# Two-layer hybrid block: SSD, convolution, latent attention and gated feed-forward

A Trainium2 kernel in Tile, and a series of changes to it. Each change is traced through the code, then its result is given.

For each of two layers the kernel runs a bidirectional state-space scan, a gated convolution, a latent attention over four head pairs and a gated feed-forward, on 1152 tokens held as three chunks of 384. In `mm3`, TensorE multiplies operands split into high and low float32r parts, three products per term, into PSUM tiles from `bank`, whose tags `A`, `T` and `V` have five, two and one slots. Python generators (`ssd_states`, `conv_in`, `token_major`, `ssd_out`, `latents`, `adas`, `conv_taps`) are stepped by a schedule string and by the attention loop, which fixes the code order of their instructions. `load_w` passes weights through `ws` staging tiles into `wh` and `wl` tiles, while `adas` multiplies from its `ws` tiles directly. Tile derives waits from the accesses to a tile and gives each tag's slots out in the order of first writes.

## The inputs

The reference program's inputs, by name, type and shape:

~~~text
x_prompt: float32 [1, 128, 1024]
x_sample: float32 [1, 1024, 1024]
c: float32 [1, 1024]
cache_ckv: float32 [1, 2, 128, 128]
cache_krope: float32 [1, 2, 128, 32]
state_ssd: float32 [1, 2, 2, 4, 64, 64]
c_ctx: float32 [1024]
w_ada: float32 [2, 1024, 6144]
b_ada: float32 [2, 6144]
g_mix: float32 [2, 1024]
w_in: float32 [2, 1024, 1704]
g_q: float32 [2, 256]
w_uq: float32 [2, 256, 768]
g_kv: float32 [2, 128]
w_ukv: float32 [2, 128, 1024]
ssd_conv_w: float32 [2, 5, 512]
ssd_conv_b: float32 [2, 512]
ssd_dt_bias: float32 [2, 2, 4]
ssd_a_log: float32 [2, 2, 4]
ssd_d: float32 [2, 2, 4]
ssd_norm_g: float32 [2, 256]
cm_conv_w: float32 [2, 31, 256]
cm_conv_b: float32 [2, 256]
cm_ln_g: float32 [2, 256]
cm_ln_b: float32 [2, 256]
w_out: float32 [2, 1024, 1024]
g_ffn: float32 [2, 1024]
w_gate: float32 [2, 1024, 2816]
w_up: float32 [2, 1024, 2816]
w_down: float32 [2, 2816, 1024]
g_final: float32 [1024]
~~~

## The kernel

This version passes the check below. Parts that the changes do not touch are left out, as marked.

~~~python
from itertools import chain as chain_
import numpy as np
import concourse.bass as bass
import concourse.tile as tile
from concourse import mybir
F32 = mybir.dt.float32
F32R = mybir.dt.float32r
I32 = mybir.dt.int32
AF = mybir.ActivationFunctionType
ALU = mybir.AluOpType
AX = mybir.AxisListType
L = 2
D = 1024
KD = 8
TP = 128
TS = 1024
T = TP + TS
CH = 384
NC3 = 3
FF = 2816
NF = FF // 128
NH = 8
NPAIR = 4
SCALE = 96 ** -0.5
RSQRT_MAGIC = float(0x5F3759DF)
XP = 2
XW = TP + TS + 3 * XP
CPD = 15
CW = TP + TS + 3 * CPD
CO = CW - 2 * CPD
PAR = {}
# ... lines 32 to 36 left out
NPAR = _o
ROW = {"dtb": 0, "alog": 8, "dd": 16, "gq": 24, "gkv": 280}
NROW = 408
CST = {n: 128 * i for i, n in enumerate(("ident", "LE", "GE", "GT", "LT"))}
NCST = 5 * 128 + 2
def segs(c):
    return [(0, TP, 0), (TP, CH, 1)] if c == 0 else [(0, CH, 1)]
def build(tc, nc, ap, dbg=None):
    V, S, G, PE, Q = nc.vector, nc.scalar, nc.gpsimd, nc.tensor, nc.sync
    PSUM = bass.MemoryType.PSUM
    def pool(name, side="left", space=None, bufs=1):
        kw = {"space": space} if space is not None else {"side": side, "reuse_waits": "tile"}
        return tc.alloc_tile_pool(name=name, bufs=bufs, **kw)
    def dump(name, t):
        if dbg and name in dbg:
            Q.dma_start(ap["dbg_" + name], t)
# ... lines 53 to 58 left out
    def bank(tag):
        n = {"A": 5, "T": 2, "V": 1}[tag]
        return ps.tile([128, 512], F32, tag=tag, name="ps" + tag, bufs=n)
    def add_to(eng, out, a, b):
        eng.tensor_tensor(out, a, b, ALU.add)
    def lo_part(eng, out, x, hi):
        eng.tensor_tensor(out, x, hi.bitcast(F32), ALU.subtract)
    def copy(out, x):
        S.activation(out, x, AF.Copy)
    def load_w(src, eng=None, pool_=None, name=""):
        n = src.free_size() if not isinstance(src.free_size, int) else src.free_size
        st = wp.tile([128, 1024], F32, tag="ws", name="ws", bufs=3)
        Q.dma_start(st[:, :n], src)
        if pool_ is None:
            wh = wp.tile([128, 1024], F32R, tag="wh", name="wh", bufs=4)
            wl = wp.tile([128, 1024], F32R, tag="wl", name="wl", bufs=4)
        else:
            wh = pool_.tile([128, n], F32R, name="wh" + name)
            wl = pool_.tile([128, n], F32R, name="wl" + name)
# ... lines 78 to 80 left out
    def mm3(out, terms):
        n = len(terms)
        for i, (sh, sl, mh, ml) in enumerate(terms):
            PE.matmul(out, sh, mh, start=i == 0, stop=False)
            PE.matmul(out, sh, ml, start=False, stop=False)
            PE.matmul(out, sl, mh, start=False, stop=i == n - 1)
    def hl_tile(name, dt=F32R):
        return hl_pool.tile([128, KD * CH], dt, tag="hl", name=name, bufs=6)
    def hl_chunk(name):
        return hl_tile(name).rearrange("p (k t) -> p k t", k=KD)
    cst = const.tile([128, NCST], F32, name="cst")
    par = const.tile([128, NPAR], F32, name="par")
    rows = const.tile([128, NROW], F32, name="rows")
    rt = const.tile([128, 2, 9, 32], F32, name="rt")
    gtlt = const.tile([128, 256], F32R, name="gtlt")
    ones = const.tile([128, 128], F32, name="ones")
    cond = const.tile([128, KD, 32], F32, name="cond")
    modT = [const.tile([128, 48, 2], F32, name=f"mod{l}") for l in range(L)]
    amod = [const.tile([128, 2, KD, 2], F32, name=f"am{l}") for l in range(L)]
    cin = const.tile([128, KD, 2], F32, name="cin")
# ... lines 101 to 108 left out
    msk = cst[:, NCST - 2:NCST]
    M_in = (cst[:, CST["LE"]:CST["LE"] + 128], cst[:, CST["GE"]:CST["GE"] + 128])
    M_st = (cst[:, CST["GT"]:CST["GT"] + 128], cst[:, CST["LT"]:CST["LT"] + 128])
    M_sr = (gtlt[:, 0:128], gtlt[:, 128:256])
    def P(name, i):
        return par[:, PAR[name] + i:PAR[name] + i + 1]
    def small(w, tag, bufs=2):
        return sm.tile([128, w], F32, tag=tag, name=tag, bufs=bufs)
    def rsqrt(v, w):
        y = small(w, "ry")
        t = small(w, "rt")
        V.tensor_scalar(y.bitcast(I32), v.bitcast(I32), -0.5, RSQRT_MAGIC, ALU.mult, ALU.add)
        for _ in range(3):
            V.scalar_tensor_tensor(t, y, -0.5, y, ALU.mult, ALU.mult)
            V.tensor_mul(t, t, v)
            V.scalar_tensor_tensor(y, t, 1.5, y, ALU.add, ALU.mult)
        return y
    def spread(r, dg, tag):
        dg = dg.rearrange("p (a b) -> p a b", a=3)
        V.tensor_mul(dg, ident.unsqueeze(1).to_broadcast([128, 3, 128]),
                     r.unsqueeze(2).to_broadcast([128, 3, 128]))
        b = bank(tag)
        PE.matmul(b[:, :CH], ones, dg.rearrange("p a b -> p (a b)"), start=True, stop=True)
        return b
    KO = (0, 4, 1, 5, 2, 6, 3, 7)
    def adas(rounds, stage=None, ahead=2):
        stage = stage or wp
        steps = [(l, r, q, k) for l, r in rounds for q in range(4) for k in range(0, KD, 2)]
        loads = []
        m = None
        for n in range(len(steps) + ahead):
            if n < len(steps):
                l, r, q, k = steps[n]
                loads.append(stage.tile([128, 1024], F32, tag="ws", name="ws", bufs=ahead + 1))
                Q.dma_start(loads[-1], ap["w_ada"][l, r, q, k // 2])
            if n >= ahead:
                l, r, q, k = steps[n - ahead]
                st = loads.pop(0)
                if k == 0:
                    m = sm.tile([128, 128], F32, tag="ms", name="ms", bufs=2)
                b = bank("A")
                for kk in range(2):
                    for j in range(4):
                        o = 512 * kk + 128 * j
                        PE.matmul(b[32 * j:32 * j + 32, :128], cond[:, k + kk, :], st[:, o:o + 128],
                                  start=kk == 0, stop=kk == 1)
                if k:
                    add_to(V, m, b[:, :128], m)
                else:
                    copy(m, b[:, :128])
                if k == KD - 2:
                    ada_end(l, r, q, m)
            yield
    def ada_end(l, r, q, m):
        b = bank("T")
        PE.transpose(b[:, :128], m, ident)
        src = b[:, :128].rearrange("p (j c) -> p j c", j=4)[:, :, 0:2]
        bias = par[:, PAR["b_ada"] + 48 * l + 16 * r:PAR["b_ada"] + 48 * l + 16 * r + 16]
        bias = bias.rearrange("p (j q) -> p j q", j=4)[:, :, q].unsqueeze(2).to_broadcast([128, 4, 2])
        dst = modT[l][:, 16 * r:16 * r + 16, :].rearrange("p (j q) c -> p j q c", j=4)[:, :, q]
        V.tensor_add(dst, src, bias)
        for which, rr, base, nm in ((0, 0, 8, "g_mix"), (1, 2, 32, "g_ffn")):
            if r == rr:
                g = par[:, PAR[nm] + 8 * l:PAR[nm] + 8 * l + 8].rearrange("p (j q) -> p j q", j=2)
                g = g[:, :, q].unsqueeze(2).to_broadcast([128, 2, 2])
                V.scalar_tensor_tensor(amod[l][:, which].rearrange("p (j q) c -> p j q c", j=2)[:, :, q],
                                       modT[l][:, base:base + 8, :].rearrange("p (j q) c -> p j q c", j=2)[:, :, q],
                                       1.0, g, ALU.add, ALU.mult)
    def drain(g):
        for _ in g:
            pass
    def ntile(p, tag, bufs):
        return p.tile([128, CH], F32, tag=tag, name=tag, bufs=bufs)
    def norm_r(x, p, sqs=None):
        if sqs is None:
            acc = [ntile(p, "na", 2), ntile(p, "na", 2)]
            for k in range(KD):
                sq = acc[k] if k < 2 else ntile(p, "nq", 1)
                S.activation(sq, x[:, k, :], AF.Square)
                if k >= 2:
                    add_to(V, acc[k % 2], sq, acc[k % 2])
        else:
            sq = [sqs[:, k] for k in range(KD)]
            for k in range(KD):
                S.activation(sq[k], x[:, k, :], AF.Square)
                if 0 < k < KD - 2:
                    add_to(G, sq[0], sq[k], sq[0])
            acc = [sq[0], sq[-2], sq[-1]]
        b = bank("V")
# ... lines 198 to 203 left out
        V.reduce_sum(v, b[:, 0:3 * n].rearrange("p (t j) -> p t j", t=3), axis=AX.X)
        V.tensor_scalar(v, v, 1.0 / D, 1e-6, ALU.mult, ALU.add)
        tag, n = ("nr", 1) if sqs is None else ("nu", 2)
        rb = spread(rsqrt(v, 3), ntile(p, tag, n), "T")
        if sqs is not None:
            return rb[:, :CH]
        rs = ntile(p, "nr", 1)
        copy(rs, rb[:, :CH])
        return rs
    def norm_mod(x, c, l, which, p, rs=None):
        rs = rs or norm_r(x, p)
        sh = 0 if which == 0 else 24
        hh, hl = hl_chunk("hh"), hl_chunk("hl")
        for n, k in enumerate(KO):
            u = ntile(p, "nu", 2)
            if n % 2:
# ... lines 220 to 233 left out
    def x_pools():
        ps_ = [pool("nrm", side="right")]
        X = [None] * NC3
        for c in (2, 1, 0):
            ps_.append(pool(f"x{c}", side="right"))
            X[c] = ps_[-1].tile([128, KD, CH], F32, name=f"x{c}")
        return X, ps_
    def release(ps_):
        for p in reversed(ps_):
            p.release()
    X, xps = x_pools()
    np_ = xps[0]
    def load_gw(l):
        return [load_w(ap["w_fm"][l, 4 + m], (V, G)[m % 2]) for m in range(4)]
# ... lines 248 to 259 left out
    xs_dram = [dram.tile([128, KD, CH], F32, name=f"xsave{c}") for c in range(NC3)]
    H = [norm_mod(X[c], c, 0, 0, np_, rs if c == 0 else None) for c in range(NC3)]
    sp.release()
    for l in range(L):
        Q.dma_start(rows, ap["rows"][l].partition_broadcast(128))
        z_dram = dram.tile([128, 9, 256], F32, name=f"z{l}")
        m_dram = [{k: dram.tile([128, n, CH], F32, name=f"mixed{l}_{c}_{k}")
                   for k, n in ((0, 2), (2, 1), (3, 1), (4, 2), (6, 2))} for c in range(NC3)]
        release(xps)
        def h_terms(c, w):
            hh, hl = H[c]
            return [(w[0][:, 128 * k:128 * k + 128], w[1][:, 128 * k:128 * k + 128], hh[:, k], hl[:, k])
                    for k in KO]
        r4 = pool("r4")
        def r4t(name):
            return r4.tile([128, CW], F32, tag="r4", name=name, bufs=5)
        w0p = pool("w0p")
        NZ = 264
# ... lines 278 to 285 left out
        dtr = sm.tile([128, 2, 9, 4], F32, tag="dtr", name="dtr", bufs=1)
        dtb = rows[:, 0:8].rearrange("p (d h) -> p d h", d=2)
        for c in range(NC3):
# ... lines 289 to 295 left out
            for t in range(3 * c, 3 * c + 3):
# ... lines 297 to 301 left out
                zs = w0p.tile([128, 256], F32, tag="zs", name="zs", bufs=2)
# ... lines 303 to 306 left out
            for m in range(4):
                wx = 20 * l + 5 * m
                r2 = w0p.tile([128, CH + XP], F32, tag="xt", name="xt", bufs=2)
# ... lines 310 to 316 left out
        def tmp(w, tag, bufs, dt=F32):
            return w1p.tile([128, w], dt, tag=tag, name=tag, bufs=bufs)
        tmp(512, "mv", 3, F32R)
        tmp(512, "E", 4)
        def xcol(t):
            return 128 * t + (XP if t else 0)
        def st_(name, w=72, dt=F32):
            return w1p.tile([128, w], dt, name=name)
# ... lines 325 to 341 left out
        S.activation(ea, rows[:, 8:16], AF.Exp)
        def v4(x):
            return x.rearrange("p (d c h) -> p d c h", d=2, c=9)
        V.tensor_scalar_mul(ea, ea, -1.0)
# ... lines 346 to 360 left out
        if l == 0:
            dump("dt", dt)
        xst = w1p.tile([128, 9, 256], F32, name="xst")
        Hin = w1p.tile([128, 8, 2, 128], F32, name="Hin")
# ... lines 365 to 369 left out
        def ssd_states():
            for c in range(9):
                b0 = bank("T")
                for m in range(3):
                    PE.transpose(b0[:, 128 * m:128 * m + 128], xc[m][:, xcol(c):xcol(c) + 128], ident)
                copy(xst[:, c], b0[:, :256])
                bt = tmp(128, "bt", 3)
                copy(bt, b0[:, 256:384])
                xw = tmp(512, "of", 2).rearrange("p (d h q) -> p d h q", d=2, h=4)
                G.tensor_tensor(xw, xst[:, c].rearrange("p (h q) -> p h q", h=4).unsqueeze(1).to_broadcast([128, 2, 4, 64]),
                                v4(wd)[:, :, c, :].unsqueeze(3).to_broadcast([128, 2, 4, 64]), ALU.mult)
                b0 = bank("T")
                for g in range(2):
                    PE.matmul(b0[64 * g:64 * g + 64, :256].rearrange("p (d h q) -> p d h q", d=2, h=2),
                              bt[:, 64 * g:64 + 64 * g], xw[:, :, 2 * g:2 * g + 2, :], start=True, stop=True)
                if c == 0:
                    fin = tmp(256, "y", 2)
                    copy(fin, b0[:, :256])
                    Q.dma_start(ap["new_ssd"][l], fin)
                    yield
                    continue
                if c < 8:
                    for h in range(2):
                        V.scalar_tensor_tensor(Hin[:, c, 0, 64 * h:64 * h + 64], Hin[:, c - 1, 0, 64 * h:64 * h + 64],
                                               dtv[:, 0, c, h:h + 1], b0[:, 64 * h:64 * h + 64], ALU.mult, ALU.add)
                if c > 1:
                    copy(Hin[:, c - 2, 1], b0[:, 128:256])
                if c < 8:
                    yield
            for c in range(8, 1, -1):
                for h in range(2):
                    hs = Hin[:, c - 2, 1, 64 * h:64 * h + 64]
                    V.scalar_tensor_tensor(hs, Hin[:, c - 1, 1, 64 * h:64 * h + 64], dtv[:, 1, c, h:h + 1], hs,
                                           ALU.mult, ALU.add)
        def ssd_out():
            yz, late = [], None
            def tail():
                k, ys = late
                for j in range(2):
                    tb = bank("V")
                    for t in range(3):
                        PE.transpose(tb[:, 128 * t:128 * t + 128], ys[t][:, 128 * j:128 * j + 128], ident)
                    mo = tmp(CH, "sg", 2)
                    S.activation(mo, tb[:, :CH], AF.Copy, scale=P("ng", 2 * l + j))
                    S.dma_start(m_dram[k][4][:, j], mo)
            for c in range(9):
                o = xcol(c)
                W = [tmp(512, "E", 4).rearrange("p (h t) -> p h t", h=4) for _ in range(2)]
                for d in range(2):
                    G.tensor_tensor(W[d], M_in[d].unsqueeze(1).to_broadcast([128, 4, 128]),
                                    v4(dt)[:, d, c, :].unsqueeze(2).to_broadcast([128, 4, 128]), ALU.mult)
                add_to(V, W[0], W[1], W[0])
                W = W[0]
                gb = [bank("A"), bank("A")]
                for g in range(2):
                    PE.matmul(gb[g][:, :128], xc[2][64 * g:64 * g + 64, o:o + 128],
                              xc[3][64 * g:64 * g + 64, o:o + 128], start=True, stop=True)
                for g in range(2):
                    V.tensor_mul(W[:, 2 * g:2 * g + 2], W[:, 2 * g:2 * g + 2],
                                 gb[g][:, :128].unsqueeze(1).to_broadcast([128, 2, 128]))
                db = bank("A")
                for d in range(2):
                    for i, (dd, en) in enumerate(((dah, V), (dal, G))):
                        mv = tmp(512, "mv", 3, F32R).rearrange("p (h t) -> p h t", h=4)
                        en.tensor_tensor(mv, M_in[d].unsqueeze(1).to_broadcast([128, 4, 128]),
                                        v4(dd.bitcast(F32))[:, d, c, :].unsqueeze(2).to_broadcast([128, 4, 128]), ALU.mult)
                        PE.matmul(db, M_sr[d], mv.rearrange("p h t -> p (h t)"), start=d + i == 0, stop=d + i == 2)
                E = tmp(512, "E", 4).rearrange("p (h t) -> p h t", h=4)
                S.activation(E, db.rearrange("p (h t) -> p h t", h=4), AF.Exp)
                V.tensor_mul(E, E, W)
                if c == 8:
                    lat["ct"] = r4t("ct")
                    G.tensor_copy(lat["ct"][:, 0:1], E[:, 0, 0:1])
                if late:
                    tail()
                    late = None
                yb = bank("T")
                for h in range(4):
                    PE.matmul(yb[:, 64 * h:64 * h + 64], E[:, h], xst[:, c, 64 * h:64 * h + 64], start=True, stop=True)
                y = tmp(256, "y", 2)
                e = G if c < 5 else V
                e.tensor_tensor(y.rearrange("p (h q) -> p h q", h=4), xst[:, c].rearrange("p (h q) -> p h q", h=4),
                                dsum.unsqueeze(2).to_broadcast([128, 4, 64]), ALU.mult)
                V.tensor_add(y, y, yb[:, :256])
                if c:
                    of = tmp(512, "of", 2).rearrange("p (d h q) -> p d h q", d=2, h=4)
                    for g in range(2):
                        ob = bank("T")
                        PE.matmul(ob[:, :256], xc[3][64 * g:64 * g + 64, o:o + 128],
                                  Hin[64 * g:64 * g + 64, c - 1].rearrange("p d n -> p (d n)"), start=True, stop=True)
                        V.tensor_mul(of[:, :, 2 * g:2 * g + 2], ob[:, :256].rearrange("p (d h q) -> p d h q", d=2, h=2),
                                     v4(ex[:, 0:72])[:, :, c, 2 * g:2 * g + 2].unsqueeze(3).to_broadcast([128, 2, 2, 64]))
                    for d in range(2):
                        add_to(e, y, of[:, d].rearrange("p h q -> p (h q)"), y)
                z = tmp(256, "zr", 4)
                Q.dma_start(z, z_dram[:, c])
                V.tensor_mul(z, z, y)
                S.activation(y, z, AF.Square, accum_out=ssz[:, c:c + 1])
                yz.append(z)
                if c % 3 == 2:
                    v = small(3, "nv")
                    V.tensor_scalar(v, ssz[:, c - 2:c + 1], 1.0 / 256, 1e-6, ALU.mult, ALU.add)
                    r = rsqrt(v, 3)
                    for t in range(3):
                        V.tensor_scalar_mul(yz[t], yz[t], r[:, t:t + 1])
                    late = (c // 3, yz)
                    yz = []
                yield
            tail()
        glu = [None, None]
        def conv_in():
            for j in range(2):
                g = glu[j] = r4t(f"glu{j}")
                for a in (0, CPD + TP, CW - CPD):
                    G.memset(g[:, a:a + CPD], 0.0)
                gw = [load_w(ap["w_fm"][l, 2 * j + i]) for i in range(2)]
                for c in range(NC3):
                    pa, pb = bank("A"), bank("A")
                    mm3(pa[:, :CH], h_terms(c, gw[0]))
                    mm3(pb[:, :CH], h_terms(c, gw[1]))
                    sg = tmp(CH, "sg", 2)
                    S.activation(sg, pb[:, :CH], AF.Sigmoid)
                    for a, b, s in segs(c):
# ... lines 493 to 495 left out
        NT1 = 416
        lat = {}
        KC = ((0, 512), (512, 896), (896, 1280))
        def split(hi, lo, x):
            copy(hi, x)
            V.tensor_sub(lo, x, hi.bitcast(F32))
        def latent(c):
            if c not in lat:
                t = hl_tile(f"lat{c}")
                lat[c] = (t[:, :4 * CH].rearrange("p (i j t) -> p i j t", i=2, j=2),
                          t[:, 4 * CH:4 * CH + 1024].rearrange("p (i t) -> p i t", i=2),
                          tmp(512, "krr", 1))
            return lat[c]
        def token_major():
            w1 = [load_w(ap["w_t1"][l, i], V) for i in range(4)]
            tail = iter(())
            for c in range(NC3):
                ss = small(6, "ss")
# ... lines 514 to 535 left out
        def token_tail(c, tns, ss):
# ... lines 537 to 544 left out
                def half(x, i):
                    return x.rearrange("p (a h i) -> p a h i", a=2, h=2)[:, :, i, :]
# ... lines 547 to 571 left out
            for j in (2, 0, 1):
# ... lines 573 to 577 left out
                else:
                    for a, b, s in segs(c):
                        o = 128 if c == 0 and s else 0
                        split(ck[:, 0, o + a:o + b], ck[:, 1, o + a:o + b], b0[:, a:b])
        def step(g, n=1):
            for _ in range(n):
                next(g, None)
        st, cv, tm, so = ssd_states(), conv_in(), token_major(), ssd_out()
        gens = {"c": cv, "S": st, "t": tm, "o": so}
        KT = []
        vt = {}
        def latents():
            _, ck, kr = latent(0)
            old = tmp(128, "bt", 3)
            Q.dma_start(old, ap["ckvT"][l])
            split(ck[:, 0, 128:256], ck[:, 1, 128:256], old)
            for i in range(4):
                Q.dma_start(kr[32 * i:32 * i + 32, 128:256], ap["krT"][l])
            lat["w"] = [load_w(ap[n][l], V if n == "w_ukv" else G) for n in ("w_ukv", "w_uqr", "w_uqn")]
            yield
            def rope(c):
                k0, k1 = KC[c]
                for kt, a, b in zip(KT, (64, 0), (128, 64)):
                    split(kt[a:b, 0, k0:k1], kt[a:b, 1, k0:k1], lat[c][2][a:b, :k1 - k0])
            KT.extend(hl_tile(f"K{i}")[:, :2560].rearrange("p (j t) -> p j t", j=2) for i in range(2))
            rope(0)
            yield
            rope(1)
            yield
            while lat["t"] < 9:
                next(tm)
            vt[0] = hl_tile("vv", F32)[:, :2560].rearrange("p (t n) -> p t n", t=10)
            prep_k(0, (0, 1))
            prep_v(0, (0, 1))
            drain(tm)
            rope(2)
        def prep_v(r, cs=range(NC3)):
            if r:
                vt[r] = hl_tile("vv", F32)[:, :2560].rearrange("p (t n) -> p t n", t=10)
            w = lat["w"][0]
            for c in cs:
                ck = lat[c][1]
                for t in range(KC[c][0] // 128, KC[c][1] // 128):
                    b0 = bank("A")
                    o = 128 * t - KC[c][0]
                    mm3(b0[:, :256], [(ck[:, 0, o:o + 128], ck[:, 1, o:o + 128],
                                       w[0][:, 512 + 256 * r:768 + 256 * r], w[1][:, 512 + 256 * r:768 + 256 * r])])
                    copy(vt[r][:, t], b0[:, :256])
        def prep_k(i, cs=range(NC3)):
            w = lat["w"][0]
            for c in cs:
                a, b = KC[c]
                b0 = bank("A")
                ck = lat[c][1]
                mm3(b0[:, :b - a], [(w[0][:, 128 * i:128 * i + 128], w[1][:, 128 * i:128 * i + 128],
                                     ck[:, 0, :b - a], ck[:, 1, :b - a])])
                for j in range(2):
                    p0, p1 = 64 * j, 64 * j + 64
                    copy(KT[j][p0:p1, 0, a:b], b0[p0:p1, :b - a])
                    V.tensor_sub(KT[j][p0:p1, 1, a:b], b0[p0:p1, :b - a], KT[j][p0:p1, 0, a:b].bitcast(F32))
        gens["l"] = latents()
        for x in "cSSSSScSSScSooccoctotottotototlolltl":
            step(gens[x])
        for x in "cStl":
            drain(gens[x])
        _, wr, wq = lat["w"]
        qr = {}
        def prep_r(r, cs=range(NC3)):
            if r not in qr:
                qr[r] = at.tile([128, T], F32, tag="qr", name="qr", bufs=1)
            for c in cs:
                tb = [at.tile([128, CH], F32, tag="tb", name="tb", bufs=4) for _ in range(2)]
                for n in range(2):
                    Q.dma_start(tb[n], ap["rf"][:, c, n])
                    b0 = bank("A")
                    o = 512 * n + 128 * r
                    mm3(b0[:, :CH], [(wr[0][:, o + 256 * k:o + 256 * k + 128], wr[1][:, o + 256 * k:o + 256 * k + 128],
                                      lat[c][0][:, 0, k], lat[c][0][:, 1, k]) for k in range(2)])
                    V.tensor_mul(tb[n], tb[n], b0[:, :CH])
                add_to(V, qr[r][:, CH * c:CH * c + CH], tb[0], tb[1])
        drain(so)
        w1p.release()
# ... lines 660 to 664 left out
        def prep_q(i, c):
            b0 = bank("A")
            mm3(b0[:, :CH], [(wq[0][:, 512 * k + 128 * i:512 * k + 128 * i + 128], wq[1][:, 512 * k + 128 * i:512 * k + 128 * i + 128],
                              lat[c][0][:, 0, k], lat[c][0][:, 1, k]) for k in range(2)])
            out = []
            for j in range(2):
                q = at.tile([128, 2, CH], F32R, tag=f"q{j}", name=f"q{j}", bufs=2)
# ... lines 672 to 676 left out
                mk = msk[p0:p1, i % 2:i % 2 + 1]
                S.activation(q[p0:p1, 0], src, AF.Copy, scale=mk)
                V.scalar_tensor_tensor(q[p0:p1, 1], src, mk, q[p0:p1, 0].bitcast(F32), ALU.mult, ALU.subtract)
                out.append(q)
            return out
        class Tile_:
            def __init__(self, i, t, q, mo):
                self.i, self.t, self.q, self.mo = i, t, q, mo
                self.sl = small(8, "sl", 3)
                self.prs = []
            def scores(self, j):
# ... lines 688 to 691 left out
                pr = at.tile([128, T], F32, tag="P", name="P", bufs=4)
                mx = small(4, "mx", 3)
                bs = []
                for b, (k0, w) in enumerate(blocks):
                    b0 = bank("A")
                    bs.append(b0)
                    mm3(b0[:, :w], [(q[:, 0, o:o + 128], q[:, 1, o:o + 128], KT[j][:, 0, k0:k0 + w], KT[j][:, 1, k0:k0 + w])])
                    V.reduce_max(mx[:, b:b + 1], b0[:, :w], axis=AX.X)
                if n > 1:
                    V.reduce_max(mx[:, 3:4], mx[:, 0:3], axis=AX.X)
                V.tensor_scalar_mul(mx[:, 3:4], mx[:, 3:4] if n > 1 else mx[:, 0:1], -SCALE)
                for b, (k0, w) in enumerate(blocks):
                    S.activation(pr[:, CH * b:CH * b + w], bs[b][:, :w], AF.Exp, bias=mx[:, 3:4], scale=SCALE,
                                 accum_out=sl[:, 3 * j + b:3 * j + b + 1])
                self.prs.append(pr)
                if j == 1:
                    lv = sl[:, 0:6].rearrange("p (j b) -> p j b", j=2)
# ... lines 709 to 713 left out
            def attend(self):
# ... lines 715 to 718 left out
                for a in range(0, len(kts), 2):
# ... lines 720 to 725 left out
                    pt = at.tile([128, 512], F32, tag="pt", name="pt", bufs=3)
# ... lines 727 to 729 left out
                    else:
                        copy(pt[:, :w], tb[:, :w])
                    for u, kt in enumerate(grp):
                        for j in range(2):
                            h = 2 * (i % 2) + j
# ... lines 735 to 739 left out
                dl = at.tile([128, 2, 128], F32, tag="dl", name="dl", bufs=2)
                V.tensor_tensor(dl, ident.unsqueeze(1).to_broadcast([128, 2, 128]),
                                sl[:, 6:8].unsqueeze(2).to_broadcast([128, 2, 128]), ALU.mult)
                rb = bank("T")
                for j in range(2):
                    PE.matmul(rb[64 * j:64 * j + 64, :128], ones[:, 0:64], dl[:, j], start=True, stop=True)
                rs = at.tile([128, 128], F32, tag="rs", name="rs", bufs=2)
                copy(rs, rb[:, :128])
                V.tensor_mul(mo[:, 128 * (t % 3):128 * (t % 3) + 128], ob[:, :128], rs)
                if t % 3 == 2:
                    (S if i == 3 else Q).dma_start(m_dram[t // 3][i if i > 1 else 0][:, i % 2 if i < 2 else 0], mo)
        acc = [None, None]
        def conv_taps():
            ct = lat["ct"]
            for j in range(2):
                w0 = 62 * l + 31 * j
                acc[j] = r4t(f"acc{j}")
                G.tensor_scalar(acc[j][:, :CO], glu[j][:, 0:CO], P("cw", w0), P("cb", 2 * l + j), ALU.mult, ALU.add)
                yield
                for t in range(1, 31):
                    G.tensor_scalar(ct[:, :CO], glu[j][:, t:t + CO], P("cw", w0 + t), 1.0, ALU.mult, ALU.mult)
                    add_to(G, acc[j][:, :CO], ct[:, :CO], acc[j][:, :CO])
                    yield
        def conv_norm(c):
            sg_ = [(a, b, 384 * c + CPD * s) for a, b, s in segs(c)]
            b0 = bank("A")
            for a, b, o in sg_:
                for j in range(2):
                    PE.matmul(b0[:, a:b], ones, acc[j][:, o + a:o + b], start=j == 0, stop=j == 1)
            cen = [at.tile([128, CH], F32, tag="tb", name="cen", bufs=4) for _ in range(2)]
            for a, b, o in sg_:
                for j in range(2):
                    V.scalar_tensor_tensor(cen[j][:, a:b], b0[:, a:b], -1.0 / 256, acc[j][:, o + a:o + b],
                                           ALU.mult, ALU.add)
            yield
            sq = at.tile([128, CH], F32, tag="tb", name="lsq", bufs=4)
            S.activation(sq, cen[0], AF.Square)
            s2 = at.tile([128, CH], F32, tag="tb", name="lsr", bufs=4)
            S.activation(s2, cen[1], AF.Square)
            add_to(V, sq, s2, sq)
            yield
            b0 = bank("T")
            for t in range(3):
                PE.matmul(b0[:, t:t + 1], sq[:, 128 * t:128 * t + 128], ones[:, 0:1], start=True, stop=True)
            v = small(3, "nv")
            V.tensor_scalar(v, b0[:, 0:3], 1.0 / 256, 1e-5, ALU.mult, ALU.add)
            dg = at.tile([128, CH], F32, tag="tb", name="dg", bufs=4)
            r = rsqrt(v, 3)
            yield
            rb = spread(r, dg, "A")
            for j in range(2):
                V.scalar_tensor_tensor(cen[j], cen[j], P("lg", 2 * l + j), rb[:, :CH], ALU.mult, ALU.mult)
                S.activation(cen[j], cen[j], AF.Silu, bias=P("lb", 2 * l + j))
                Q.dma_start(m_dram[c][6][:, j], cen[j])
        taps = conv_taps()
        ag = adas([(0, 1), (0, 2), (1, 0), (1, 1), (1, 2)]) if l == 0 else iter(())
        norms = chain_(*(conv_norm(c) for c in range(NC3)))
        prev = iter(())
        qs = {}
        for i in range(NPAIR):
            if i:
                prep_k(i)
            if i == 2:
                prep_r(1)
            qs[i, 0] = prep_q(i, 0)
            for c in range(NC3):
                mo = at.tile([128, CH], F32, tag="mo", name="mo", bufs=2)
                for t in range(3 * c, 3 * c + 3):
                    cur = Tile_(i, t, qs[i, c], mo)
                    cur.scores(0)
                    if i == 2 and t == 1:
                        prep_v(1)
                    next(ag, None)
                    next(prev, None)
                    cur.scores(1)
                    next(ag, None)
                    drain(prev)
                    prev = cur.attend()
                    if t == 3 * c and c + 1 < NC3:
                        qs[i, c + 1] = prep_q(i, c + 1)
                    if t % 2:
                        next(ag, None)
                    for _ in range(3):
                        next(taps, None)
                    if 9 * i + t >= 25:
                        next(norms, None)
        drain(prev)
        drain(norms)
# ... lines 828 to 832 left out
        MX = []
        for c in range(NC3):
            mf = mp.tile([128, KD, CH], F32, tag="mf", name="mf", bufs=2)
# ... lines 836 to 838 left out
            for k in (4, 5, 6, 7, 0, 1, 2, 3):
                copy(mh[:, k], mf[:, k])
                lo_part((V, G)[k % 2], ml[:, k], mf[:, k], mh[:, k])
            MX.append((mh, ml))
            Q.dma_start(X[c], ap["xT"][:, c] if l == 0 else xs_dram[c])
        def wo_group(m, w, c):
            mh, ml = MX[c]
            b0 = bank("A")
            mm3(b0[:, :CH], [(w[0][:, 128 * k:128 * k + 128], w[1][:, 128 * k:128 * k + 128], mh[:, k], ml[:, k])
                             for k in (4, 5, 6, 7, 0, 1, 2, 3)])
            for a, b, s in segs(c):
                V.scalar_tensor_tensor(X[c][:, m, a:b], b0[:, a:b], modT[l][:, 16 + m, s:s + 1], X[c][:, m, a:b],
                                       ALU.mult, ALU.add)
        wo = [load_w(ap["w_out"][l, m]) for m in range(4)]
        for c in range(NC3):
# ... lines 854 to 856 left out
        H = []
# ... lines 858 to 864 left out
        def gate_up(f):
            wg = load_w(ap["w_gate"][l, f])
            wu = load_w(ap["w_up"][l, f])
            fh = fp.tile([128, T], F32R, tag="fh", name="fh", bufs=3)
            fl = fp.tile([128, T], F32R, tag="fl", name="fl", bufs=3)
            fts[f] = (fh, fl)
            for c in range(NC3):
# ... lines 872 to 874 left out
                sg = fp.tile([128, CH], F32, tag="fs", name="fs", bufs=2)
# ... lines 876 to 901 left out
        def apply(c, rs):
            for k in range(KD):
                if c or k in (1, 4):
                    G.tensor_tensor(X[c][:, k], X[c][:, k], rs, ALU.mult)
                    S.activation(X[c][:, k], X[c][:, k], AF.Copy, scale=P("g_final", k))
                else:
                    V.scalar_tensor_tensor(X[c][:, k], X[c][:, k], P("g_final", k), rs, ALU.mult, ALU.mult)
                if k % 2:
                    Q.dma_start(ap["yT"][:, c, k - 1:k + 1], X[c][:, k - 1:k + 1])
        nextH = []
        count = [0]
        def down(bl, last=None):
            ws = [load_w(ap["w_down"][l, 2 * bl + i]) for i in range(2)]
            def group(m, c):
                count[0] += 1
                b0 = bank("A" if last or count[0] % 2 else "T")
                mm3(b0[:, :CH], [(ws[i][0][:, 128 * m:128 * m + 128], ws[i][1][:, 128 * m:128 * m + 128],
                                  fts[2 * bl + i][0][:, CH * c:CH * c + CH], fts[2 * bl + i][1][:, CH * c:CH * c + CH])
                                 for i in range(2)])
                for a, b, s in segs(c):
                    V.scalar_tensor_tensor(X[c][:, m, a:b], b0[:, a:b], modT[l][:, 40 + m, s:s + 1], X[c][:, m, a:b],
                                           ALU.mult, ALU.add)
# ... lines 924 to 942 left out
        H = nextH
# ... lines 944 to 963 left out
def layouts(i):
    f = {k: np.asarray(v) for k, v in i.items()}
    A = np.ascontiguousarray
# ... lines 967 to 996 left out
    def pp(a):
        return a.reshape(-1, 128).T
# ... lines 999 to 1014 left out
    fmt = np.stack([np.tile(cos.T, (4, 1)), np.tile(sin.T, (4, 1))], axis=1)
    o["rf"] = A(fmt.reshape(128, 2, NC3, CH).transpose(0, 2, 1, 3))
    return o
OUTS = {"yT": (128, NC3, KD, CH), "new_ckv": (L, 128, 128), "new_krope": (L, 128, 32), "new_ssd": (L, 128, 256)}
def results(r):
    y = np.asarray(r["yT"]).transpose(1, 3, 2, 0).reshape(T, D)
    ssd = np.asarray(r["new_ssd"]).reshape(L, 2, 64, 2, 2, 64).transpose(0, 3, 1, 4, 5, 2).reshape(1, L, 2, 4, 64, 64)
    A = np.ascontiguousarray
    return (A(y[None, :TP]), A(y[None, TP:]), np.asarray(r["new_ckv"])[None], np.asarray(r["new_krope"])[None], A(ssd))
def kernel(**inputs):
    import concourse.bacc as bacc
    from concourse.bass_utils import run_bass_kernel_spmd
    arrays = layouts(inputs)
    nc = bacc.Bacc("TRN2", target_bir_lowering=False, num_devices=1)
    ap = {n: nc.dram_tensor(n, a.shape, mybir.dt.from_np(a.dtype), kind="ExternalInput").ap() for n, a in arrays.items()}
    for n, s in OUTS.items():
        ap[n] = nc.dram_tensor(n, s, F32, kind="ExternalOutput").ap()
    with tile.TileContext(nc, schedule_with_timeline_sim=True) as tc:
        build(tc, nc, ap)
    r = run_bass_kernel_spmd(nc, [arrays], core_ids=[0])
    return results(r.results[0])
~~~

## The check

Each version is built for the chip and then run in the instruction-level simulator with its race detector on. The run must end, and the outputs must be finite and agree with the reference within bounds. A version can fail by a data race (a PSUM bank conflict among them), a semaphore race, a deadlock, NaN or inf, wrong values, a read of memory that it has not written, or a refusal by the build. The simulator fills memory that was never written with NaN and refuses most reads of bytes that still belong to an earlier tile. Tile gives a tile its slot at its first write; tiles of one tag take their slots in the order in which the code first writes them, while other ready work may be reordered; a deadlock over slots is found when the kernel is built.

## Change 1, to the kernel above

~~~diff
--- before.py
+++ after.py
@@ -145,18 +145,15 @@
                 l, r, q, k = steps[n - ahead]
                 st = loads.pop(0)
                 if k == 0:
-                    m = sm.tile([128, 128], F32, tag="ms", name="ms", bufs=2)
-                b = bank("A")
+                    b = bank("A")
                 for kk in range(2):
                     for j in range(4):
                         o = 512 * kk + 128 * j
                         PE.matmul(b[32 * j:32 * j + 32, :128], cond[:, k + kk, :], st[:, o:o + 128],
-                                  start=kk == 0, stop=kk == 1)
-                if k:
-                    add_to(V, m, b[:, :128], m)
-                else:
+                                  start=k + kk == 0, stop=k + kk == KD - 1)
+                if k == KD - 2:
+                    m = sm.tile([128, 128], F32, tag="ms", name="ms", bufs=2)
                     copy(m, b[:, :128])
-                if k == KD - 2:
                     ada_end(l, r, q, m)
             yield
     def ada_end(l, r, q, m):
@@ -414,12 +411,11 @@
                     S.dma_start(m_dram[k][4][:, j], mo)
             for c in range(9):
                 o = xcol(c)
-                W = [tmp(512, "E", 4).rearrange("p (h t) -> p h t", h=4) for _ in range(2)]
-                for d in range(2):
-                    G.tensor_tensor(W[d], M_in[d].unsqueeze(1).to_broadcast([128, 4, 128]),
-                                    v4(dt)[:, d, c, :].unsqueeze(2).to_broadcast([128, 4, 128]), ALU.mult)
-                add_to(V, W[0], W[1], W[0])
-                W = W[0]
+                W = tmp(512, "E", 4).rearrange("p (h t) -> p h t", h=4)
+                for h in range(4):
+                    S.activation(W[:, h], M_in[0], AF.Copy, scale=v4(dt)[:, 0, c, h:h + 1])
+                for h in range(4):
+                    V.scalar_tensor_tensor(W[:, h], M_in[1], v4(dt)[:, 1, c, h:h + 1], W[:, h], ALU.mult, ALU.add)
                 gb = [bank("A"), bank("A")]
                 for g in range(2):
                     PE.matmul(gb[g][:, :128], xc[2][64 * g:64 * g + 64, o:o + 128],
@@ -429,17 +425,19 @@
                                  gb[g][:, :128].unsqueeze(1).to_broadcast([128, 2, 128]))
                 db = bank("A")
                 for d in range(2):
-                    for i, (dd, en) in enumerate(((dah, V), (dal, G))):
+                    for i, dd in enumerate((dah, dal)):
                         mv = tmp(512, "mv", 3, F32R).rearrange("p (h t) -> p h t", h=4)
-                        en.tensor_tensor(mv, M_in[d].unsqueeze(1).to_broadcast([128, 4, 128]),
-                                        v4(dd.bitcast(F32))[:, d, c, :].unsqueeze(2).to_broadcast([128, 4, 128]), ALU.mult)
+                        if i:
+                            for h in range(4):
+                                S.activation(mv[:, h], M_in[d], AF.Copy, scale=v4(dd.bitcast(F32))[:, d, c, h:h + 1])
+                        else:
+                            V.tensor_tensor(mv, M_in[d].unsqueeze(1).to_broadcast([128, 4, 128]),
+                                            v4(dd.bitcast(F32))[:, d, c, :].unsqueeze(2).to_broadcast([128, 4, 128]),
+                                            ALU.mult)
                         PE.matmul(db, M_sr[d], mv.rearrange("p h t -> p (h t)"), start=d + i == 0, stop=d + i == 2)
                 E = tmp(512, "E", 4).rearrange("p (h t) -> p h t", h=4)
                 S.activation(E, db.rearrange("p (h t) -> p h t", h=4), AF.Exp)
                 V.tensor_mul(E, E, W)
-                if c == 8:
-                    lat["ct"] = r4t("ct")
-                    G.tensor_copy(lat["ct"][:, 0:1], E[:, 0, 0:1])
                 if late:
                     tail()
                     late = None
@@ -447,8 +445,7 @@
                 for h in range(4):
                     PE.matmul(yb[:, 64 * h:64 * h + 64], E[:, h], xst[:, c, 64 * h:64 * h + 64], start=True, stop=True)
                 y = tmp(256, "y", 2)
-                e = G if c < 5 else V
-                e.tensor_tensor(y.rearrange("p (h q) -> p h q", h=4), xst[:, c].rearrange("p (h q) -> p h q", h=4),
+                V.tensor_tensor(y.rearrange("p (h q) -> p h q", h=4), xst[:, c].rearrange("p (h q) -> p h q", h=4),
                                 dsum.unsqueeze(2).to_broadcast([128, 4, 64]), ALU.mult)
                 V.tensor_add(y, y, yb[:, :256])
                 if c:
@@ -460,7 +457,7 @@
                         V.tensor_mul(of[:, :, 2 * g:2 * g + 2], ob[:, :256].rearrange("p (d h q) -> p d h q", d=2, h=2),
                                      v4(ex[:, 0:72])[:, :, c, 2 * g:2 * g + 2].unsqueeze(3).to_broadcast([128, 2, 2, 64]))
                     for d in range(2):
-                        add_to(e, y, of[:, d].rearrange("p h q -> p (h q)"), y)
+                        add_to(V, y, of[:, d].rearrange("p h q -> p (h q)"), y)
                 z = tmp(256, "zr", 4)
                 Q.dma_start(z, z_dram[:, c])
                 V.tensor_mul(z, z, y)
@@ -750,7 +747,8 @@
                     (S if i == 3 else Q).dma_start(m_dram[t // 3][i if i > 1 else 0][:, i % 2 if i < 2 else 0], mo)
         acc = [None, None]
         def conv_taps():
-            ct = lat["ct"]
+            ct = r4t("ct")
+            G.tensor_copy(ct[:, 0:1], qs[0, 0][0][:, 0, 0:1].bitcast(F32))
             for j in range(2):
                 w0 = 62 * l + 31 * j
                 acc[j] = r4t(f"acc{j}")
~~~

The change sums all eight `k` blocks of `adas` in one `bank("A")` tile, builds `W` and the `dal` half of `mv` without GpSimd, and first writes `ct` in `conv_taps`. Two things are to be checked: whether other `bank("A")` tiles can get slots while `adas` holds `b` across yields, and whether `ct` gets its `r4` slot only after that slot's earlier readers finish.

Tag `A` has five banks. In `adas`, `b` is first written at `k == 0` and last read by `copy(m, b[:, :128])` at `k == KD - 2`, so it holds one bank over four steps. The attention loop that steps `ag` needs most in `scores`: three `b0` tiles stay until the `AF.Exp` calls that follow the complete `mx` have read them, and their readers need nothing from `adas`. One and three fit in five. The sum survives too: `start` is true only at `k + kk == 0`, `b` is the whole bank, and each `j` writes its own 32 partitions. The Trainium skill's page "PSUM — Partial Sum Buffer" limits a first matmul's clearing to its bank and the quadrants it writes.

Tag `r4` has five slots, and a release depends on all accessors of the earlier tile. The first write of `ct` stands after `drain(so)`, so every reader in `ssd_states`, `conv_in` and `ssd_out` precedes it in the code, and none needs `ct`. `glu0`, `glu1`, `ct`, `acc0` and `acc1` make five. `ct[:, :CO]` is rewritten before any tap reads it.

Verdict: it passes the check.

Result: the version passed the check.

## Change 2, on top of change 1

~~~diff
--- before.py
+++ after.py
@@ -145,15 +145,18 @@
                 l, r, q, k = steps[n - ahead]
                 st = loads.pop(0)
                 if k == 0:
-                    b = bank("A")
+                    m = sm.tile([128, 128], F32, tag="ms", name="ms", bufs=2)
+                b = bank("A")
                 for kk in range(2):
                     for j in range(4):
                         o = 512 * kk + 128 * j
                         PE.matmul(b[32 * j:32 * j + 32, :128], cond[:, k + kk, :], st[:, o:o + 128],
-                                  start=k + kk == 0, stop=k + kk == KD - 1)
+                                  start=kk == 0, stop=kk == 1)
+                if k:
+                    add_to(V, m, b[:, :128], m)
+                else:
+                    copy(m, b[:, :128])
                 if k == KD - 2:
-                    m = sm.tile([128, 128], F32, tag="ms", name="ms", bufs=2)
-                    copy(m, b[:, :128])
                     ada_end(l, r, q, m)
             yield
     def ada_end(l, r, q, m):
@@ -411,11 +414,12 @@
                     S.dma_start(m_dram[k][4][:, j], mo)
             for c in range(9):
                 o = xcol(c)
-                W = tmp(512, "E", 4).rearrange("p (h t) -> p h t", h=4)
-                for h in range(4):
-                    S.activation(W[:, h], M_in[0], AF.Copy, scale=v4(dt)[:, 0, c, h:h + 1])
-                for h in range(4):
-                    V.scalar_tensor_tensor(W[:, h], M_in[1], v4(dt)[:, 1, c, h:h + 1], W[:, h], ALU.mult, ALU.add)
+                W = [tmp(512, "E", 4).rearrange("p (h t) -> p h t", h=4) for _ in range(2)]
+                for d in range(2):
+                    G.tensor_tensor(W[d], M_in[d].unsqueeze(1).to_broadcast([128, 4, 128]),
+                                    v4(dt)[:, d, c, :].unsqueeze(2).to_broadcast([128, 4, 128]), ALU.mult)
+                add_to(V, W[0], W[1], W[0])
+                W = W[0]
                 gb = [bank("A"), bank("A")]
                 for g in range(2):
                     PE.matmul(gb[g][:, :128], xc[2][64 * g:64 * g + 64, o:o + 128],
~~~

The change returns `adas` to one `bank("A")` tile per step summed into `m`, and builds `W` from two `E`-tag tiles on GpSimd, added on VectorE. Two things are to be checked: whether the three `E`-tag tiles of each chunk can get their slots among four, and whether `m` keeps its partial sum across the yields until `ada_end` reads it.

A chunk writes three `E`-tag tiles, in the order `W[0]`, `W[1]`, `E`, and the tag has four slots. `W[1]` is last read by `add_to(V, W[0], W[1], W[0])`, `W[0]` by `V.tensor_mul(E, E, W)`, and `E` by the four matmuls into `yb`. The next chunk's first tile can take the fourth slot, its second the slot of `W[1]`, its third that of `W[0]`, and the chunk after can begin in the slot of `E`. Each of these releases depends only on instructions that stand before the new tile's first write, so the slots rotate. Both GpSimd products fill all 512 columns before the VectorE add reads them.

In `adas`, `m` is a local of the generator, so the same tile is named after every `yield`. It keeps its `ms` slot until its last accessor, `PE.transpose(b[:, :128], m, ident)`. A new `m` appears only at the next `k == 0` and can go to the second slot. `copy` writes the sum at `k` = 0 and three in-place adds follow at 2, 4 and 6, before `ada_end`.

Verdict: it passes the check.

Result: the version passed the check.

## Change 3, to the kernel above

~~~diff
--- before.py
+++ after.py
@@ -139,7 +139,7 @@
         for n in range(len(steps) + ahead):
             if n < len(steps):
                 l, r, q, k = steps[n]
-                loads.append(stage.tile([128, 1024], F32, tag="ws", name="ws", bufs=ahead + 1))
+                loads.append(stage.tile([128, 1024], F32, tag="ws", name="ws", bufs=max(3, ahead + 1)))
                 Q.dma_start(loads[-1], ap["w_ada"][l, r, q, k // 2])
             if n >= ahead:
                 l, r, q, k = steps[n - ahead]
@@ -636,8 +636,10 @@
                     copy(KT[j][p0:p1, 0, a:b], b0[p0:p1, :b - a])
                     V.tensor_sub(KT[j][p0:p1, 1, a:b], b0[p0:p1, :b - a], KT[j][p0:p1, 0, a:b].bitcast(F32))
         gens["l"] = latents()
+        ag = adas([(0, 1), (0, 2), (1, 0), (1, 1), (1, 2)], None, 0) if l == 0 else iter(())
         for x in "cSSSSScSSScSooccoctotottotototlolltl":
             step(gens[x])
+            step(ag, 2)
         for x in "cStl":
             drain(gens[x])
         _, wr, wq = lat["w"]
@@ -792,7 +794,6 @@
                 S.activation(cen[j], cen[j], AF.Silu, bias=P("lb", 2 * l + j))
                 Q.dma_start(m_dram[c][6][:, j], cen[j])
         taps = conv_taps()
-        ag = adas([(0, 1), (0, 2), (1, 0), (1, 1), (1, 2)]) if l == 0 else iter(())
         norms = chain_(*(conv_norm(c) for c in range(NC3)))
         prev = iter(())
         qs = {}
~~~

The change moves the creation of `ag` before the interleaved schedule, steps it twice per entry with `ahead` at 0, and keeps at least three `ws` buffers. Two things are to be checked: whether `adas` and `load_w` can share the `ws` slots without one waiting on the other forever, and whether `ag` completes `modT` and `amod` before their readers need them.

With `ahead` 0 each step loads a block into `ws` and multiplies it into a `bank("A")` tile in the same step. Thirty entries precede the first `l`, so blocks 0 to 59 are issued. That `l` calls `load_w` three times, and the three `st` tiles take all three `ws` slots ahead of block 60. They are freed through `wh`, whose four slots hold the `w1` tiles of `token_major`, loaded once before its loop over `c`; seven `t` entries have run.

Block 60's `A` tile cannot be written, and later tiles of tag `A` stand behind it. Entry 32 is the ninth `o`, chunk 8: three `mv` tiles fill, their matmuls need `db` behind block 60, and the fourth `mv` finds no slot. The next `t`, entry 35, stands behind that `A` tile. So `ws` waits for `wh`, `wh` for `token_major`, and `token_major` for block 60's `ws`.

At the second place the order is right: 72 steps fall in the schedule, eight in the attention loop, and `wo_group` stands after it. It is never reached.

Verdict: it deadlocks.

Result: the version deadlocked.

~~~text
DeadlockException: Deadlock detected!
Tile mv_3587 (needed by I-3588, InstTensorTensor from kernel.py::434) is waiting for a slot of tag 'mv' (without tag= or offset=, a tile's tag is its name) of pool 'w1p' (bufs=3); all of that tag's slots are held by mv_3578, mv_3581, mv_3584.
Tile wh_3525 (needed by I-3527, InstActivation from kernel.py::67) is waiting for a slot of tag 'wh' (without tag= or offset=, a tile's tag is its name) of pool 'wp' (bufs=4); all of that tag's slots are held by wh_2547, wh_2553, wh_2559, wh_2565.
Tile ws_3541 (needed by I-3542, InstDMACopy from kernel.py::143) is waiting for a slot of tag 'ws' (without tag= or offset=, a tile's tag is its name) of pool 'wp' (bufs=3); all of that tag's slots are held by ws_3523, ws_3529, ws_3535.
[cut]
~~~

## Change 4, to the kernel above

~~~diff
--- before.py
+++ after.py
@@ -437,9 +437,6 @@
                 E = tmp(512, "E", 4).rearrange("p (h t) -> p h t", h=4)
                 S.activation(E, db.rearrange("p (h t) -> p h t", h=4), AF.Exp)
                 V.tensor_mul(E, E, W)
-                if c == 8:
-                    lat["ct"] = r4t("ct")
-                    G.tensor_copy(lat["ct"][:, 0:1], E[:, 0, 0:1])
                 if late:
                     tail()
                     late = None
@@ -447,8 +444,7 @@
                 for h in range(4):
                     PE.matmul(yb[:, 64 * h:64 * h + 64], E[:, h], xst[:, c, 64 * h:64 * h + 64], start=True, stop=True)
                 y = tmp(256, "y", 2)
-                e = G if c < 5 else V
-                e.tensor_tensor(y.rearrange("p (h q) -> p h q", h=4), xst[:, c].rearrange("p (h q) -> p h q", h=4),
+                V.tensor_tensor(y.rearrange("p (h q) -> p h q", h=4), xst[:, c].rearrange("p (h q) -> p h q", h=4),
                                 dsum.unsqueeze(2).to_broadcast([128, 4, 64]), ALU.mult)
                 V.tensor_add(y, y, yb[:, :256])
                 if c:
@@ -460,7 +456,7 @@
                         V.tensor_mul(of[:, :, 2 * g:2 * g + 2], ob[:, :256].rearrange("p (d h q) -> p d h q", d=2, h=2),
                                      v4(ex[:, 0:72])[:, :, c, 2 * g:2 * g + 2].unsqueeze(3).to_broadcast([128, 2, 2, 64]))
                     for d in range(2):
-                        add_to(e, y, of[:, d].rearrange("p h q -> p (h q)"), y)
+                        add_to(V, y, of[:, d].rearrange("p h q -> p (h q)"), y)
                 z = tmp(256, "zr", 4)
                 Q.dma_start(z, z_dram[:, c])
                 V.tensor_mul(z, z, y)
@@ -750,7 +746,8 @@
                     (S if i == 3 else Q).dma_start(m_dram[t // 3][i if i > 1 else 0][:, i % 2 if i < 2 else 0], mo)
         acc = [None, None]
         def conv_taps():
-            ct = lat["ct"]
+            ct = r4t("ct")
+            G.tensor_copy(ct[:, 0:1], qs[0, 0][0][:, 0, 0:1].bitcast(F32))
             for j in range(2):
                 w0 = 62 * l + 31 * j
                 acc[j] = r4t(f"acc{j}")
~~~

The change first writes `ct` in `conv_taps`, from a column of `qs[0, 0][0]`, and moves the GpSimd work on `y` in `ssd_out` to VectorE. Two things are to be checked: whether `ct` takes its `r4` slot in an order that lets every `r4` tile be placed, and whether the column of `qs[0, 0][0]` is written on all 128 partitions before `G.tensor_copy` reads it.

The printed `r4t` calls come in the order `glu0`, `glu1`, `ct`, `acc0`, `acc1`, and tag `r4` has five slots. `conv_in` is drained before the attention loop, and `drain(so)` ends `ssd_out`, so the transposes and matmuls that read `xc` also stand before the first `next(taps)`. None of them reads `ct` or `acc`. The taps keep `glu0` and `glu1` live beside `ct`, `acc0` and `acc1`: five tiles, each of which can be placed. `G.tensor_copy` is the first write of `ct`, ahead of `acc0`.

`qs[i, 0] = prep_q(i, 0)` runs at `i` = 0 before the first `next(taps)`, and Tile orders the copy behind the tile's writers. `scores` contracts `q[:, 0, o:o + 128]` over all 128 partitions in the kernel above, so `prep_q` has to fill every partition for attention itself; a row left unwritten would already break that read. The copied value never matters, because `G.tensor_scalar(ct[:, :CO], ...)` overwrites the column before `add_to` reads it. In `ssd_out` the VectorE adds to `y` are the same sums, ordered by Tile through `y`.

Verdict: it passes the check.

Result: the version passed the check.
